# A change to a kernel

A Trainium2 kernel in raw Bass. Each change is traced through the code before it is run; then its result is given, and at the end why.

## The inputs

From the reference program:

~~~python
D_MODEL = 1024
BATCH = 1
SEQ = 512
DEPTH = 1
D_HEAD = 64
NSA_HEADS = 8
NSA_KV_HEADS = 2
NSA_GROUP = NSA_HEADS // NSA_KV_HEADS
D_NSA = NSA_HEADS * D_HEAD
D_KV = NSA_KV_HEADS * D_HEAD
N_BRANCH = 3
N_GATES = NSA_HEADS * N_BRANCH
CMP_BLOCK = 32
CMP_STRIDE = 16
CMP_HIDDEN = 256
SEL_BLOCK = 64
SEL_TOPK = 16
WINDOW = 512
Q_BLOCK = 64
GMLP_GROUPS = 8
GMLP_GROUP_DIM = 64
D_GMLP = GMLP_GROUPS * GMLP_GROUP_DIM
CHUNK = 128
D_MIX = D_NSA + D_GMLP
D_PROJ = D_NSA + 6 * D_KV + N_GATES + 2 * D_GMLP
SPLITS = (D_NSA, D_NSA + D_KV, D_NSA + 2 * D_KV, D_NSA + 3 * D_KV, D_NSA + 4 * D_KV, D_NSA + 5 * D_KV, D_NSA + 6 * D_KV, D_NSA + 6 * D_KV + N_GATES)
REL_BUCKETS = 32
REL_MAX_DIST = 128
D_FF = 2816
CONV_WIDTH = 3
EPS = 1e-6
NEG_INF = -1e30
FORCED_SCORE = 1e4
_first_inputs = first_inputs
_narrow_inputs = first_inputs
CHUNK_2 = 64
QBLOCK = 128
PLE_DIM = 256
N_BRANCH_2 = 4
GDN_HEADS = 4
GDN_HEAD_DIM = 128
GDN_WIDTH = GDN_HEADS * GDN_HEAD_DIM
GDN_CONV = 4
def setup_inputs(seed=0):
    out = dict(first_inputs(seed))
    for name, value in second_inputs(seed + 1).items():
        if name != "x":
            out[name + "_2"] = value
    for name, value in third_inputs(seed + 2).items():
        if name != "x":
            out[name + "_3"] = value
    return out
def setup_inputs(seed=0):
    import zlib
    import numpy as np
    out = dict(_drawn_inputs(seed))
    spreads = {}
    factors = {'q_norm': 3.35,
     'k_norm_cmp': 6.739,
     'k_norm_slc': 4.752,
     'k_norm_win': 4.772,
     'cmp_b1_k': 8.0,
     'dt_bias_2': 3.95,
     'ctx_3': 8.0,
     'c_ctx_3': 6.907,
     'b_ada_3': 8.0,
     'attn_norm_w_3': 8.0,
     'q_norm_w_3': 8.0,
     'kv_norm_w_3': 8.0,
     'w_uq_3': 8.0,
     'w_ukv_3': 8.0,
     'lambda_q1_3': 8.0,
     'lambda_k1_3': 8.0,
     'lambda_q2_3': 8.0,
     'lambda_k2_3': 8.0,
     'subln_w_3': 29.269,
     'w_out_3': 2.673,
     'ffn_norm_w_3': 8.0,
     'router_w_3': 3.185,
     'router_b_3': 56.843,
     'w1_3': 3.167,
     'b1_3': 50.243,
     'w2_3': 3.01,
     'b2_3': 200.0}
    for name, (base, spread) in spreads.items():
        noise = np.random.default_rng([zlib.crc32(name.encode()), seed]).standard_normal(out[name].shape)
        drawn = base * np.exp(spread * noise) if base else spread * noise
        out[name] = jnp.asarray(drawn.astype(out[name].dtype))
    for name, factor in factors.items():
        out[name] = (out[name] * factor).astype(out[name].dtype)
    return out
~~~

## The kernel

This version passes the check below. Parts that the changes do not touch are left out, as marked.

~~~python
import math
from contextlib import ExitStack, contextmanager
import numpy as np
import concourse.bass as bass
from concourse import mybir
F32 = mybir.dt.float32
F32R = mybir.dt.float32r
I32 = mybir.dt.int32
U32 = mybir.dt.uint32
ALU = mybir.AluOpType
ACT = mybir.ActivationFunctionType
AX_X = mybir.AxisListType.X
P = 128
T = 512
TT = T // P
D = 1024
KD = D // P
BANK = 512
# ... lines 19 to 21 left out
NSA_HEADS, NSA_GROUPS, DH = 8, 2, 64
CMP_BLOCK, CMP_STRIDE, CMP_HIDDEN = 32, 16, 256
NCMP = (T - CMP_BLOCK) // CMP_STRIDE + 1
CMP_PAIRS = CMP_BLOCK * DH // P
REL_BUCKETS, REL_MAX_DIST = 32, 128
STRIP = T + 3 * P
# ... lines 28 to 37 left out
TA = T + CTX
DIFF_HEADS, MLA_HEADS = 4, 4
LAM_INIT = 0.8 - 0.6 * math.exp(0.0)
# ... lines 41 to 44 left out
    def __init__(self, nc, ctx, dram):
        self.nc, self.ctx, self.dram = nc, ctx, dram
        self.psum = ctx.enter_context(nc.psum_tensor("psum", [P, 8 * BANK], F32))
        self.byte_of = {}
    @contextmanager
    def tensor(self, name, shape, dtype=F32):
        with self.nc.sbuf_tensor(name, shape, dtype) as t:
            self.byte_of[t.name] = self.nc.sbuf_base - 4 * math.prod(shape[1:])
            yield t
    def keep(self, name, shape, dtype=F32):
        return self.ctx.enter_context(self.tensor(name, shape, dtype))
    def over(self, name, ap, shape):
        at = self.byte_of[ap.tensor.name] + 4 * ap.offset
        return self.nc.alloc_sbuf_tensor_at(name, shape, F32R, offset=at)
    def bank(self, n, width=BANK):
        return self.psum[:, n * BANK:n * BANK + width]
    def c(self, name):
        at, n = CONST_AT[name]
        return self.const[:, at:at + n]
    def p(self, name, n=None):
        at, width = PARAM_AT[name]
# ... lines 66 to 70 left out
            def sb(what, shape, dtype=F32):
                return ctx.enter_context(self.tensor(f"{name}_{what}", shape, dtype))
            def sem(what):
                sems.append(nc.alloc_semaphore(f"{name}_{what}"))
                return sems[-1]
# ... lines 76 to 79 left out
    def __init__(self, eng, sem):
        self.eng, self.sem, self.n = eng, sem, 0
    def then(self, instruction):
        self.n = self.n + 1
        instruction.then_inc(self.sem, 1)
    def settle(self):
        self.eng.wait_ge(self.sem, self.n)
    def do(self, instruction):
        self.then(instruction)
        self.settle()
def wait_apart(eng, sem, count, passed):
    eng.wait_ge(sem, count)
    eng.sem_inc(passed, 1)
def at(ap, n):
    if isinstance(n, int):
        return ap[:, n, :]
    return ap[:, bass.ds(n, 1), :].rearrange("p a n -> p (a n)")
# ... lines 97 to 121 left out
    pairs, grid = DH // 4, 64
# ... lines 123 to 145 left out
    half = REL_BUCKETS // 2
# ... lines 147 to 150 left out
    rows = np.zeros((P, SKEW), np.float32)
    rows[bucket, np.arange(SKEW)] = dist >= 0
    rows[REL_BUCKETS] = dist < 0
    return rows
def places(named):
    found, n = {}, 0
    for name, a in named.items():
        found[name] = (n, a.shape[1])
        n += a.shape[1]
    return found, n
CONST_AT, CONST_N = places(constants())
# ... lines 162 to 170 left out
PARAM_AT, PARAM_N = {}, 0
# ... lines 172 to 174 left out
def feature_norm(k, name, groups, matrix, scale, eps, shift=None, memory=()):
    nc = k.nc
    results = [o for _, out, _ in groups for o in out]
# ... lines 178 to 183 left out
        squared, summed, rooted, turned, scaled, shifted, stored = (
            sem(x) for x in ("squared", "summed", "rooted", "turned", "scaled", "shifted", "results_stored"))
# ... lines 186 to 188 left out
                def _(sp):
                    for n, place in enumerate(memory):
                        sp.wait_ge(scaled, n + 1)
                        sp.dma_start(place, results[n]).then_inc(stored, 16)
                    sp.wait_ge(stored, 16 * len(memory))
# ... lines 194 to 234 left out
    rows = G * parts
# ... lines 236 to 241 left out
        squared, summed, rooted, cleared, picked, turned, spread, scaled = (sem(x) for x in (
            "squared", "summed", "rooted", "rows_cleared", "columns_picked", "turned", "spread", "scaled"))
        with nc.Block() as block:
            @block.gpsimd
            def _(pool):
                pool.memset(rstd[:, :], 0.0).then_inc(cleared, 1)
                pool.tensor_copy(column[:, :].rearrange("p (n m) -> p n m", n=rows),
                                 k.c("ident")[:, 0:rows].unsqueeze(2).broadcast_to([P, rows, P // parts])).then_inc(picked, 1)
# ... lines 250 to 289 left out
    def __init__(self, leading, rest):
        self.leading, self.rest = leading, rest
class Section:
    def __init__(self, weights, units, kc, source, finish, engine, chunks=4, width=T, by_tokens=False, rows=P, spent=False, split=True):
        self.weights, self.units, self.kc, self.source = weights, units, kc, source
        self.finish, self.engine, self.chunks = finish, engine, chunks
        self.width, self.by_tokens, self.rows, self.spent = width, by_tokens, rows, spent
# ... lines 297 to 306 left out
        lo, hi = self.cuts[c]
# ... lines 308 to 311 left out
    pairs = (units - 1) // 2
# ... lines 313 to 317 left out
        pairs = 0
# ... lines 319 to 329 left out
        landed0.append([list(x) for x in lands])
# ... lines 331 to 344 left out
        apart = {}
# ... lines 346 to 418 left out
            def take(eng, q, s, u, slot, turn):
                for j in range(s.chunks):
                    eng.wait_ge(ready[slot], turn * s.chunks + done0[q][slot] + j + 1)
                    s.finish(eng, u * s.chunks + j, k.bank(4 * slot + j, s.width)[0:s.rows, :]).then_inc(emptied[slot], 1)
# ... lines 423 to 474 left out
def activates_to(dst, func, bias=None):
# ... lines 476 to 478 left out
        return eng.activation(at(dst, n), ps, func, bias=col(bias, n))
    return finish
def head_copies(dst, src):
    return [(dst[h * DH:(h + 1) * DH, h, :], src[h * DH:(h + 1) * DH, :]) for h in range(2)]
class Unit:
    def __init__(self, products, keys, bias, gate, tiles, out, group, opens, closes):
        self.products, self.keys, self.bias, self.gate = products, keys, bias, gate
        self.tiles, self.out, self.group, self.opens, self.closes = tiles, out, group, opens, closes
def attention(k, name, rounds, copies, units, results, padded=(), gating=False, joined=False):
    nc = k.nc
    sequence = [u for slot in range(2) for u in units(slot)]
    N = len(sequence)
    U = N // 2
    wide = max(u.keys for u in sequence) > BANK
    score_buffers, turn_buffers = (2, 1) if wide else (4, 2)
    keys_max = max(u.keys for u in sequence)
    G = max(u.group for u in sequence) + 1
    n_copies = len(copies(0, 0))
    LAG = 2 if wide else 3
    AHEAD = LAG + 1
    def group(n):
        return (n // U) * G + sequence[n].group
# ... lines 501 to 505 left out
    with k.stage(name) as (sb, sem):
        masked_sb = sb("masked", [P, AHEAD, keys_max])
        probs = sb("probs", [P, AHEAD, keys_max])
        top, total, inverse = (sb(x, [P, AHEAD]) for x in ("top", "total", "inverse"))
        diag = sb("diag", [P, AHEAD, P])
        turned_sb = sb("turned", [P, 2, -(-keys_max // P) * P])
        scored, masked, exped, inverted, weighed, turned, copied, taken, passed, cleared = (sem(x) for x in (
            "scores_ready", "scores_masked", "probs_ready", "sums_inverted", "weights_ready",
            "probs_turned", "probs_copied", "results_taken", "waits_passed", "padding_cleared"))
        staged, summed = ([sem(f"{x}{slot}") for slot in range(2)] for x in ("operands_staged", "values_summed"))
        def scores_bank(n, keys):
            at = n % score_buffers * (4 // score_buffers) * BANK
            return k.psum[:, at:at + keys]
# ... lines 519 to 521 left out
        def out_bank(g):
            return k.psum[:, (6 + g % 2) * BANK:(6 + g % 2) * BANK + P]
# ... lines 524 to 529 left out
        with nc.Block() as block:
            @block.gpsimd
            def _(pool):
                for place in padded:
                    pool.memset(place, 0.0).then_inc(cleared, 1)
# ... lines 535 to 608 left out
                            dve.tensor_scalar(diag[:, b, :], k.c("ident"), inverse[:, b:b + 1], u.gate,
                                              ALU.mult, ALU.mult).then_inc(weighed, 1)
# ... lines 611 to 621 left out
            def _(act):
                def body(i):
                    for step in range(N + LAG):
                        if step < N:
                            u, b = sequence[step], step % AHEAD
                            if step >= AHEAD:
                                act.wait_ge(turned, i * N + step - AHEAD + 1)
                            act.wait_ge(masked, i * N + step + 1)
                            act.activation(probs[:, b, 0:u.keys], masked_sb[:, b, 0:u.keys], ACT.Exp, scale=-1.0,
                                           bias=top[:, b:b + 1], accum_out=total[:, b:b + 1]).then_inc(exped, 1)
                        v = step - LAG
                        if v in copied_units:
                            u, c = sequence[v], copy_of(v)
                            b = c % 2
                            if c >= 2:
                                act.wait_ge(summed[(c - 2) // (C // 2)], i * (C // 2) + (c - 2) % (C // 2) + 1)
                            act.wait_ge(turned, i * N + v + 1)
                            rows = max(keys for _, keys, _ in u.tiles)
# ... lines 640 to 645 stand in the diff
        landed = sem("inputs_landed")
        with nc.Block() as block:
            @block.sync
            def _(sp):
                sp.dma_start(k.x[:, :, :], k.dram["xT"].rearrange("(k p) t -> p k t", p=P)).then_inc(landed, 16)
                sp.dma_start(k.param[:, :], k.dram["params"]).then_inc(landed, 16)
                sp.wait_ge(landed, 48)
            @block.scalar
            def _(act):
                act.dma_start(k.const[:, :], k.dram["consts"]).then_inc(landed, 16)
def bias_strips(k, strips):
    nc = k.nc
    rows = P
    skewed = nc.dram_tensor("bias_skewed", (NSA_HEADS, P * (SKEW + 1)), F32, kind="Internal").ap()
    with k.stage("strips") as (sb, sem):
        bias = sb("rel_bias", [rows, NSA_HEADS])
# ... lines 662 to 664 left out
        landed, filled, spreaded, ready, copied, back = (sem(x) for x in (
# ... lines 666 to 718 left out
            def _(sp):
                for dst, src in pairs:
                    sp.dma_start(dst, src).then_inc(moved, 16)
                sp.wait_ge(moved, 16 * len(pairs))
def compress(k, raw_kc, raw_vc, k_cmp, v_cmp):
    nc = k.nc
    N = NSA_GROUPS * NCMP
    with k.stage("compress") as (sb, sem):
        pairs = [sb(f"pairs_{x}", [P, NSA_GROUPS, T]) for x in "kv"]
# ... lines 728 to 733 left out
        cleared, placed, hidden, kept, turned, gelued, outs, copied, last_landed = (sem(x) for x in (
            "ends_cleared", "blocks_ready", "hidden_ready", "hidden_kept", "hidden_turned", "hidden_gelued", "outputs_ready",
            "outputs_copied", "second_weights_landed"))
        raw_landed, landed = ([sem(f"{x}_{y}_landed") for y in "kv"] for x in ("pairs", "weights"))
        raws = (raw_kc, raw_vc)
        with nc.Block() as block:
# ... lines 740 to 752 left out
            def _(pool):
                for n in range(2):
                    pool.memset(pairs[n][:, :, T - 1:T], 0.0).then_inc(cleared, 1)
# ... lines 756 to 781 left out
            def _(dve):
                for n in range(2):
                    dve.wait_ge(raw_landed[n], 16 * 2 * NSA_GROUPS)
                    for j in range(CMP_PAIRS):
                        dve.tensor_scalar(blocks[n][:, j, :].rearrange("p (g n) -> p g n", g=NSA_GROUPS),
                                          pairs[n][:, :, 2 * j:2 * j + CMP_STRIDE * (NCMP - 1) + 1:CMP_STRIDE],
                                          k.p(f"cmp_pe_{'kv'[n]}")[:, j:j + 1], None, ALU.add).then_inc(placed, 1)
# ... lines 789 to 791 left out
                dve.wait_ge(outs, 1)
                dve.tensor_copy(k_cmp[:, :, :].rearrange("p g n -> p (g n)"), k.bank(0, N)).then_inc(copied, 1)
                for g in range(NSA_GROUPS):
                    dve.wait_ge(outs, 2 + g)
                    dve.tensor_copy(v_cmp[0:NCMP, g, :], k.psum[0:NCMP, (1 + g) * BANK:(1 + g) * BANK + DH]
                                    ).then_inc(copied, 1)
            @block.scalar
            def _(act):
                for n in range(2):
                    for c in range(2):
                        b = 2 * n + c
                        act.wait_ge(turned, b + 1)
# ... lines 804 to 841 stand in the diff
    with k.stage("sgu") as (sb, sem):
        w = sb("w", [P, G, P])
        gain = sb("gain", [P, T])
        b = sb("b", [P, G // 2, P])
# ... lines 846 to 850 left out
        landed, masked, squared, rooted, turned, scaled, mixed, biased, gated = (sem(x) for x in (
            "inputs_landed", "w_masked", "v_squared", "v_rooted", "rstd_ready", "v_scaled", "z_ready", "z_biased",
            "results_ready"))
        with nc.Block() as block:
            @block.sync
            def _(sp):
                sp.dma_start(w[:, :, :], k.dram["sgu_wT"].rearrange("j (g i) -> j g i", g=G)).then_inc(landed, 16)
                sp.dma_start(gain[:, :], k.dram["sgu_norm"][0:1, :].broadcast_to([P, T])).then_inc(landed, 16)
# ... lines 859 to 903 left out
    units = FF_CHUNKS
# ... lines 905 to 911 left out
        gate = sb("gate", [P, 2, T])
        hidden = sb("hidden", [P, 2, T])
        landed, masked, split, ready, based, tapped, silued, timed, kept, done = ([sem(f"{x}{i}") for i in range(2)] for x in (
            "weights_landed", "weights_masked", "weights_split", "sums_ready", "last_tap", "taps_added", "gate_ready",
            "hidden_ready", "hidden_masked", "unit_done"))
# ... lines 917 to 1054 left out
        summed, centered = sem("summed"), sem("centered")
        with k.nc.Block() as block:
            @block.tensor
            def _(pe):
                for m, s in enumerate(srcs):
                    last = pe.matmul(k.bank(0), k.c("ones"), s, start=(m == 0), stop=(m == n - 1))
                last.then_inc(summed, 1)
            @block.vector
            def _(dve):
                dve.wait_ge(summed, 1)
                for s in srcs:
                    dve.scalar_tensor_tensor(s, k.bank(0), -1.0 / (n * P), s, ALU.mult, ALU.add).then_inc(centered, 1)
# ... lines 1067 to 1076 left out
        gate = sb("gate", [P, 2, T])
        part = sb("part", [P, 2, T])
        landed, masked, split, ready, opened, timed, added = ([sem(f"{x}{i}") for i in range(2)] for x in (
            "weights_landed", "weights_masked", "weights_split", "sums_ready", "gate_ready", "gated", "added"))
# ... lines 1081 to 1161 left out
def rates(k, raw, g, beta, log_f):
    nc = k.nc
    H, F = GDN_HEADS, 8
    W = H + F
    with k.stage("rates") as (sb, sem):
        bias = sb("bias", [P, 2 * H + F])
        y, mag, e, s, s2, p = (sb(x, [P, TT, W]) for x in ("y", "mag", "e", "s", "s2", "p"))
        rate = sb("rate", [P, H])
        landed, biased, exped, own, other = (sem(x) for x in (
            "biases_landed", "y_ready", "exp_ready", "vector_steps", "scalar_steps"))
        with nc.Block() as block:
            @block.sync
            def _(sp):
                sp.dma_start(bias[:, :], k.dram["rate_biases"][0:1, :].broadcast_to([P, 2 * H + F])).then_inc(landed, 16)
# ... lines 1176 to 1211 left out
        summed, copied, moved, filled = (sem(x) for x in ("sums_ready", "rows_copied", "rows_moved", "ones_filled"))
        with nc.Block() as block:
            @block.tensor
            def _(pe):
                for n in range(TT):
                    last = pe.matmul(k.psum[0:H, n * P:T], log_f[:, n, :], k.c("upto")[:, 0:T - n * P],
                                     start=(n == 0), stop=(n == TT - 1))
                last.then_inc(summed, 1)
            @block.vector
            def _(dve):
                dve.wait_ge(summed, 1)
                dve.tensor_copy(row[:, 0, :], k.psum[0:H, 0:T]).then_inc(copied, 1)
                dve.tensor_scalar(row[:, 1, :], k.psum[0:H, 0:T], -1.0, None, ALU.mult).then_inc(copied, 1)
            @block.gpsimd
            def _(pool):
                pool.memset(f_query[:, :, :], 1.0).then_inc(filled, 1)
                pool.memset(f_key[:, :, :], 1.0).then_inc(filled, 1)
# ... lines 1229 to 1237 left out
    nc, pairs = k.nc, 4
    M = 4
    first = [0, BANK, 2 * BANK, BANK + 3 * P]
# ... lines 1241 to 1244 left out
        qs, ks, vs = sb("q", [P, 2, 2, T]), sb("k", [P, 2, T]), sb("v", [P, 2, TT, P])
        mag, soft, att = (sb(x, [P, 2, COLS]) for x in ("mag", "softplus", "att"))
        scored, absed, exped, logged, added, soft_ready, summed, weighed, valued, cleared = (sem(x) for x in (
            "scores_ready", "magnitudes", "exps", "logs", "softplus_added", "softplus_ready", "sums_ready",
            "weights_ready", "values_summed", "padding_cleared"))
        staged, taken = ([sem(f"{x}{slot}") for slot in range(2)] for x in ("operands_staged", "results_taken"))
# ... lines 1251 to 1260 left out
            def _(pool):
                pool.memset(qs[:, :, :, :], 0.0).then_inc(cleared, 1)
# ... lines 1263 to 1343 left out
                    def take(slot):
                        dve.wait_ge(valued, i * M + 2 * slot + 2)
                        dst = at(out, 2 * i + slot)
                        dve.tensor_tensor(dst, k.bank(6 + slot), dst, ALU.mult).then_inc(taken[slot], 1)
# ... lines 1348 to 1362 left out
        def sb(what, shape):
            return ctx.enter_context(k.tensor(f"fox_{what}", shape, F32))
# ... lines 1365 to 1388 left out
def delta_rule(k, qkv, g, beta, out):
# ... lines 1390 to 1419 left out
            def mask(name):
                return k.c(name)[:, 0:P].unsqueeze(1).broadcast_to([P, H, P])
# ... lines 1422 to 1585 left out
    with k.stage("delta_scan") as (sb, sem):
# ... lines 1587 to 1591 left out
        N = T // C
        with nc.Block() as block:
            @block.gpsimd
            def _(pool):
                pool.memset(state[:, 0, :, :], 0.0).then_inc(cleared, 1)
# ... lines 1597 to 1687 left out
            def _(dve):
                for out, a, b in triples:
                    dve.tensor_tensor(out, a, b, ALU.mult).then_inc(done, 1)
# ... lines 1691 to 1693 left out
        def sb(what, shape, stack=ctx):
            return stack.enter_context(k.tensor(f"second_{what}", shape, F32))
# ... lines 1696 to 1728 left out
            def _(sp):
                sp.dma_start(per_layer[:, :, :], k.dram["pT"].rearrange("(c p) t -> p c t", p=P)).then_inc(landed, 16)
                sp.wait_ge(landed, 16)
# ... lines 1732 to 1741 left out
        def sb(what, shape):
            return ctx.enter_context(k.tensor(f"second_{what}", shape, F32))
# ... lines 1744 to 1765 left out
                def _(dve):
                    for n in range(4):
                        dve.tensor_tensor(wide[:, n, pad:pad + T], wide[:, n, pad:pad + T], lin[:, n, :],
                                          ALU.mult).then_inc(opened_, 1)
                @block.gpsimd
                def _(pool):
                    pool.memset(wide[:, :, 0:pad], 0.0).then_inc(cleared, 1)
# ... lines 1773 to 1802 left out
def lay_out_second(i, a, p):
# ... lines 1804 to 1812 left out
    gates = units_of(w[:, 7696:], 1)
# ... lines 1814 to 1822 left out
def modulation(k, mod):
    nc = k.nc
    with ExitStack() as ctx:
# ... lines 1826 to 1832 left out
        with k.stage("ada_turn") as (sb, sem):
            turned, biased = sem("turned"), sem("biased")
            with nc.Block() as block:
                @block.tensor
                def _(pe):
                    for n in range(6 * KD):
                        last = pe.transpose(k.psum[:, 2 * n:2 * n + 2], rows[:, n * P:(n + 1) * P], k.c("ident")[0:2, 0:2])
                    last.then_inc(turned, 1)
                @block.vector
                def _(dve):
# ... lines 1843 to 1849 stand in the diff
        own, summed, exped = sem("vector_steps"), sem("sums_ready"), sem("exps_ready")
        lam = k.p("lambdas")
        with nc.Block() as block:
            @block.vector
            def _(dve):
                step = Steps(dve, own)
                step.then(dve.tensor_tensor(prod[:, 0:1], lam[:, 0:1], lam[:, 1:2], ALU.mult))
                step.then(dve.tensor_tensor(prod[:, 1:2], lam[:, 2:3], lam[:, 3:4], ALU.mult))
                for n, (part, stream, weight) in enumerate(((1, 0, "attn_norm_w"), (1, 1, "attn_norm_w"), (4, 0, "ffn_norm_w"))):
                    step.then(dve.scalar_tensor_tensor(gains[:, n, :], mod[:, part * KD:(part + 1) * KD, stream], 1.0,
                                                       k.p(weight), ALU.add, ALU.mult))
# ... lines 1861 to 1867 stand in the diff
                pe.matmul(k.bank(0, 2), k.c("ones"), prod[:, :], start=True, stop=True).then_inc(summed, 1)
            @block.scalar
            def _(act):
                act.wait_ge(summed, 1)
                act.activation(exps[:, :], k.bank(0, 2), ACT.Exp).then_inc(exped, 1)
def rotate(k, name, pairs):
    nc = k.nc
    with k.stage(name) as (sb, sem):
        turn, keep = sb("turned", [P, 2, T]), sb("kept", [P, 2, T])
        swapped, own, done = sem("swapped"), sem("vector_steps"), sem("rotated")
        with nc.Block() as block:
            @block.tensor
            def _(pe):
                for n, (_, x) in enumerate(pairs):
                    if n >= 2:
                        pe.wait_ge(own, 2 * (n - 1))
                    pe.matmul(k.bank(n % 2), k.c("rope_swap"), x, start=True, stop=True).then_inc(swapped, 1)
            @block.vector
            def _(dve):
                for n, (out, x) in enumerate(pairs):
                    dve.wait_ge(swapped, n + 1)
                    if n >= 2:
                        dve.wait_ge(done, n - 1)
                    dve.tensor_tensor(turn[:, n % 2, :], k.bank(n % 2), k.c("rope_sin"), ALU.mult).then_inc(own, 1)
# ... lines 1892 to 1898 stand in the diff
            return stack.enter_context(k.tensor(f"third_{what}", shape, F32))
        dq, dk, dv = sb("dq", [P, 4, T]), sb("dk", [P, 4, TA]), sb("dv", [P, TA // P, 4 * P])
        cq, ckv, kr = sb("cq", [P, 2, T]), sb("ckv", [P, 1, TA]), sb("kr", [P, 1, TA])
        zeros = sb("zeros", [P, TA])
        with ExitStack() as inputs:
            hc = sb("ctx_normed", [P, KD, CTX], inputs)
            with ExitStack() as raw:
                cx = sb("ctx", [P, KD, CTX], raw)
                with k.stage("ctx_in") as (sb2, sem):
# ... lines 1908 to 1910 left out
                        def _(sp):
                            sp.dma_start(cx[:, :, :], d["ctxT"].rearrange("(k p) t -> p k t", p=P)).then_inc(landed, 16)
                            sp.wait_ge(landed, 16)
                        @block.gpsimd
                        def _(pool):
                            pool.memset(zeros[:, :], 0.0).then_inc(cleared, 1)
# ... lines 1917 to 1938 left out
            ], room={"parts": [mix]})
        rotate(k, "rope_diff", [(dq[:, n, :], dq[:, n, :]) for n in range(4)]
               + [(dk[:, n, CTX:TA], dk[:, n, CTX:TA]) for n in range(4)] + [(kr[:, 0, CTX:TA], kr[:, 0, CTX:TA])])
        halves = [(0, BANK), (BANK, TA)]
        feature_norm(k, "latent_norm", [([cq[:, n, :] for n in range(2)], [cq[:, n, :] for n in range(2)],
# ... lines 1944 to 1962 stand in the diff
        kn, mv = dk, dv
        def queries(eng, n, ps):
            return eng.activation(qn[:, n, :] if n < 4 else qr[:, n - 4, :], ps, ACT.Copy, scale=scale)
        def shifted(finish, first):
            return lambda eng, n, ps: finish(eng, n + first, ps)
        project(k, "proj3b", [
# ... lines 1969 to 1972 left out
            Section(d["w3_uk"], 1, 1, ckv[:, :, CTX:TA], lambda eng, n, ps: eng.activation(kn[:, n, CTX:TA], ps, ACT.Copy),
                    "scalar"),
            Section(d["w3_uv"], 1, 1, ckv, lambda eng, n, ps: eng.activation(mv[:, n, :], ps, ACT.Copy), "scalar",
                    chunks=3, by_tokens=True),
            Section(d["w3_uv"], 1, 1, ckv[:, :, 3 * P:TA], lambda eng, n, ps: eng.activation(mv[:, 3 + n, :], ps, ACT.Copy),
# ... lines 1978 to 1999 stand in the diff
    tokens_of = table[P:(B + 1) * P, :].rearrange("(b p) one -> b (p one)", p=P)
    with k.stage("route") as (sb, sem):
        top, ids = sb("top", [P, TT, 8]), sb("ids", [P, TT, 8], U32)
        idf, neg = sb("ids_f", [P, TT, 8]), sb("neg", [P, TT])
        ex, total, inv = sb("exps", [P, TT, K]), sb("total", [P, TT]), sb("inverse", [P, TT])
# ... lines 2005 to 2010 left out
        own, exped, ranked, started, ended, mapped, filled, scattered, loaded, cast, turned = (sem(x) for x in (
# ... lines 2012 to 2064 left out
            def _(act):
                act.wait_ge(own, 12)
                for t in range(TT):
                    act.activation(ex[:, t, :], top[:, t, 0:K], ACT.Exp, bias=neg[:, t:t + 1],
                                   accum_out=total[:, t:t + 1]).then_inc(exped, 1)
# ... lines 2070 to 2104 left out
            def _(sp):
                sp.wait_ge(own, 12)
                sp.dma_start(tokens_of, fill[:, :]).then_inc(filled, 16)
                sp.wait_ge(scattered, 16 * TT * K)
                sp.dma_start(row_i[:, :], tokens_of).then_inc(loaded, 16)
def experts(k, rows, row_of, block_expert, bias_parts, results):
    nc, d = k.nc, k.dram
    UNITS, HALVES, LOADS, LEADING = 4, 12, 6, 4
    HALF, WIDE = 2 * P, KD // 2 * BANK
    INVERSE = 1.0 / SWIGLU_ALPHA
    SILU_LIMIT = SWIGLU_ALPHA * LIMIT / (1.0 + math.exp(-SWIGLU_ALPHA * LIMIT))
    with k.stage("experts") as (sb, sem):
# ... lines 2117 to 2158 left out
        with nc.Block() as block:
# ... lines 2160 to 2273 left out
                    def mask(h):
                        act.wait_ge(landed[h], b * 16 + 16)
                        act.wait_ge(consumed, b * HALVES + h + HALVES - LEADING + 1)
                        act.copy(leading[h % LEADING], place(ring, h)).then_inc(masked, 1)
# ... lines 2278 to 2317 left out
            def _(dve):
# ... lines 2319 to 2368 left out
                for u in range(UNITS):
                    dve.tensor_tensor(pick[0:2 * UNITS, u, :], k.c("ident")[0:2 * UNITS, 2 * u:2 * u + 1].broadcast_to([2 * UNITS, P]),
                                      k.c("ident")[0:2 * UNITS, 2 * u + 1:2 * u + 2].broadcast_to([2 * UNITS, P]),
                                      ALU.add).then_inc(picked, 1)
                split_x(0, 0)
                blocks(dve, body)
def third_block(k):
    nc, d = k.nc, k.dram
    with ExitStack() as ctx:
# ... lines 2378 to 2389 stand in the diff
                        mod[:, bass.ds(n + first, 1), 0:1].rearrange("p a b -> p (a b)")
                    return eng.scalar_tensor_tensor(at(k.x, n), ps, g, at(k.x, n), ALU.mult, ALU.add)
                return finish
            project(k, "out3", [Section(d["w_out_3"], 2, KD, mix, gated_residual(2 * KD), "vector", spent=True)])
# ... lines 2394 to 2396 left out
        gate = sb("gate", [P, TT, TOP_K])
        dest = sb("dest", [P, TT, TOP_K], I32)
        by_expert = sb("gate_by_expert", [EXPERTS, T])
        rows = nc.dram_tensor("token_rows", (T + 1, D), F32, kind="Internal").ap()
        results = nc.dram_tensor("expert_rows", ((SLOTS_MAX + 2) * P, D), F32, kind="Internal").ap()
        residual = nc.dram_tensor("residual_kept", (P, KD * T), F32, kind="Internal").ap()
        bias_parts = nc.dram_tensor("bias_parts", (EXPERTS, 2 * 4, BANK), F32, kind="Internal").ap()
        with ExitStack() as routing:
            row_of = sb("row_of", [P, SLOTS_MAX + 2], I32, routing)
            block_expert = sb("block_expert", [1, SLOTS_MAX + 3], I32, routing)
            with ExitStack() as deciding:
                logits, bias = sb("logits", [P, TT, EXPERTS], F32, deciding), sb("router_b", [P, EXPERTS], F32, deciding)
# ... lines 2409 to 2418 left out
def token_rows(k, rows, bias, bias_parts, residual):
    nc = k.nc
    with k.stage("token_rows") as (sb, sem):
        by_token, zero = sb("by_token", [P, TT, D]), sb("zero", [1, D])
        b1, b1_leading, b1_rest = sb("b1", [P, BANK]), sb("b1_leading", [P, BANK], F32R), sb("b1_rest", [P, BANK], F32R)
        turned, copied, cleared, stored, b1_landed, b1_raised, b1_masked, b1_split = (sem(x) for x in (
# ... lines 2425 to 2464 left out
def combine(k, results, gate, dest, by_expert, mod, residual):
    nc = k.nc
    with k.stage("combine") as (sb, sem):
# ... lines 2468 to 2472 left out
        N = TT * TOP_K
        with nc.Block() as block:
            @block.sync
            def _(sp):
                sp.dma_start(b2[:, :], k.dram["b2_3"]).then_inc(landed, 16)
                sp.dma_start(k.x[:, :, :].rearrange("p k t -> p (k t)"), residual).then_inc(back, 16)
# ... lines 2479 to 2594 left out
def kernel(**inputs):
# ... lines 2596 to 2599 left out
    dram = {n: nc.dram_tensor(f"in_{n}", v.shape, F32, kind="ExternalInput").ap() for n, v in arrays.items()}
    dram["out"] = nc.dram_tensor("out", (D, T), F32, kind="ExternalOutput").ap()
# ... lines 2602 to 2604 left out
~~~

## The check

Each version is built for the chip and then run in the instruction-level simulator with its race detector on. The run must end, and the outputs must be finite and agree with the reference within bounds. A version can fail by a data race, a semaphore race, a deadlock, NaN or inf, wrong values, a read of memory that it has not written, or a refusal by the build. The simulator fills memory that was never written with NaN and refuses most reads of bytes that still belong to an earlier tile.

## Change 1, to the kernel above

~~~diff
--- before.py
+++ after.py
@@ -640,6 +640,173 @@
                             act.copy(turned_sb[0:rows, b, 0:len(u.tiles) * P],
                                      turned_bank(v)[0:rows, 0:len(u.tiles) * P]).then_inc(copied, 1)
                 loop(act, body)
+class Pair:
+    def __init__(self, products, keys, biases, gate, tiles, outs, group, opens, closes):
+        self.products, self.keys, self.biases, self.gate = products, keys, biases, gate
+        self.tiles, self.outs, self.group, self.opens, self.closes = tiles, outs, group, opens, closes
+def paired_attention(k, name, pairs, results, joined=False, apart=False):
+    nc = k.nc
+    NP = len(pairs)
+    wide = max(u.keys for u in pairs) > BANK
+    LAG, HELD = (1, 1) if wide else (2, 2)
+    DEEP = LAG + 1
+    keys_max = max(u.keys for u in pairs)
+    moves = [(p, hs) for p in range(NP) for hs in (((0,), (1,)) if apart else ((0, 1),))]
+    per = len(moves) // NP
+    groups = []
+    for p, hs in moves:
+        g = pairs[p].group[hs[0]]
+        if g not in groups:
+            groups.append(g)
+    def group(e):
+        p, hs = moves[e]
+        return groups.index(pairs[p].group[hs[0]])
+    with k.stage(name) as (sb, sem):
+        masked_sb = sb("masked", [P, DEEP, 2, keys_max])
+        probs = sb("probs", [P, DEEP, 2, keys_max])
+        top, total, inverse = (sb(x, [P, DEEP, 2]) for x in ("top", "total", "inverse"))
+        diag = sb("diag", [P, DEEP, 2, P])
+        turned_sb = sb("turned", [P, 2, 2 * BANK])
+        scored, masked, exped, inverted, gated, weighed, turned, copied, summed, taken, passed = (sem(x) for x in (
+            "scores_ready", "scores_masked", "probs_ready", "sums_inverted", "inverses_gated", "weights_ready", "probs_turned",
+            "probs_copied", "values_summed", "results_taken", "waits_passed"))
+        def scores_bank(p, h, keys):
+            first = (2 * h if wide else 2 * (p % HELD) + h) * BANK
+            return k.psum[:, first:first + keys]
+        def turned_at(h):
+            return (4 + (h if not (apart or joined) else 0)) * BANK
+        def out_bank(g):
+            return k.psum[:, (6 + g % 2) * BANK:(6 + g % 2) * BANK + P]
+        with nc.Block() as block:
+            @block.tensor
+            def _(pe):
+                def scores(p):
+                    u = pairs[p]
+                    if p >= HELD:
+                        pe.wait_ge(masked, 2 * (p - HELD + 1))
+                    last = {}
+                    for m, (lefts, rights) in enumerate(u.products):
+                        for lo in range(0, u.keys, BANK):
+                            hi = min(lo + BANK, u.keys)
+                            for h in range(2):
+                                last[h] = pe.matmul(scores_bank(p, h, u.keys)[:, lo:hi], lefts[h], rights[h][:, lo:hi],
+                                                    start=(m == 0), stop=(m == len(u.products) - 1))
+                    for h in range(2):
+                        last[h].then_inc(scored, 1)
+                def turn(e):
+                    p, hs = moves[e]
+                    u, b = pairs[p], p % DEEP
+                    pe.wait_ge(weighed, p + 1)
+                    if e:
+                        pe.wait_ge(copied, e)
+                    for h in hs:
+                        for n, (lo, keys, _) in enumerate(u.tiles):
+                            last = pe.matmul(k.psum[0:keys, turned_at(h) + n * P:turned_at(h) + (n + 1) * P],
+                                             probs[:, b, h, lo:lo + keys], diag[:, b, h, :],
+                                             start=(not joined or (h == 0 and n % (BANK // P) == 0)),
+                                             stop=(not joined or h == 1), skip_group_check=joined)
+                    last.then_inc(turned, 1)
+                def values(e):
+                    p, hs = moves[e]
+                    u, g = pairs[p], group(e)
+                    pe.wait_ge(copied, e + 1)
+                    if u.opens and g >= 2:
+                        pe.wait_ge(taken, g - 1)
+                    for n, (_, keys, of) in enumerate(u.tiles):
+                        for h in hs if not joined else (0,):
+                            at_h = 0 if apart or joined else h * BANK
+                            last = pe.matmul(out_bank(g)[u.outs[h][0]:u.outs[h][1], :], of[h],
+                                             turned_sb[0:keys, e % 2, at_h + n * P:at_h + (n + 1) * P],
+                                             start=(u.opens and n == 0), stop=(u.closes and n == len(u.tiles) - 1))
+                    last.then_inc(summed, 1)
+                for step in range(NP + LAG + 1):
+                    if step < NP:
+                        scores(step)
+                    v, w = step - LAG, step - LAG - 1
+                    if apart:
+                        if 0 <= v < NP:
+                            turn(2 * v)
+                        if 0 <= w:
+                            values(2 * w + 1)
+                        if 0 <= v < NP:
+                            turn(2 * v + 1)
+                            values(2 * v)
+                    else:
+                        if 0 <= v < NP:
+                            turn(v)
+                        if 0 <= w:
+                            values(w)
+            @block.vector
+            def _(dve):
+                def mask(p):
+                    u, b = pairs[p], p % DEEP
+                    for h in range(2):
+                        if p >= DEEP:
+                            dve.wait_ge(exped, 2 * (p - DEEP) + h + 1)
+                        wait_apart(dve, scored, 2 * p + h + 1, passed)
+                        dve.tensor_tensor_reduce(masked_sb[:, b, h, 0:u.keys], scores_bank(p, h, u.keys), u.biases[h],
+                                                 -1.0, 3.0e38, ALU.add, ALU.min, top[:, b, h:h + 1]).then_inc(masked, 1)
+                def weigh(p):
+                    u, b = pairs[p], p % DEEP
+                    dve.wait_ge(exped, 2 * p + 2)
+                    dve.reciprocal(inverse[:, b, :], total[:, b, :]).then_inc(inverted, 1)
+                    dve.wait_ge(inverted, p + 1)
+                    if u.gate is not None:
+                        dve.tensor_tensor(inverse[:, b, :], inverse[:, b, :], u.gate, ALU.mult).then_inc(gated, 1)
+                        dve.wait_ge(gated, p + 1)
+                    if p >= DEEP:
+                        dve.wait_ge(turned, per * (p - DEEP + 1))
+                    dve.tensor_tensor(diag[:, b, :, :], k.c("ident").unsqueeze(1).broadcast_to([P, 2, P]),
+                                      inverse[:, b, :].unsqueeze(2).broadcast_to([P, 2, P]), ALU.mult).then_inc(weighed, 1)
+                def take(e):
+                    p, hs = moves[e]
+                    if not pairs[p].closes:
+                        return
+                    dve.wait_ge(summed, e + 1)
+                    dve.tensor_copy(results(pairs[p].group[hs[0]]), out_bank(group(e))).then_inc(taken, 1)
+                for step in range(NP + LAG + 2):
+                    if step < NP:
+                        mask(step)
+                    x = step - LAG - 1 if apart else step - LAG - 2
+                    if apart and 0 <= x < NP:
+                        take(2 * x)
+                    v = step if wide else step - 1
+                    if 0 <= v < NP:
+                        weigh(v)
+                    if 0 <= x < NP:
+                        take(2 * x + 1 if apart else x)
+            @block.scalar
+            def _(act):
+                def exp(p, h):
+                    u, b = pairs[p], p % DEEP
+                    if p >= DEEP:
+                        act.wait_ge(turned, per * (p - DEEP + 1))
+                    act.wait_ge(masked, 2 * p + h + 1)
+                    act.activation(probs[:, b, h, 0:u.keys], masked_sb[:, b, h, 0:u.keys], ACT.Exp, scale=-1.0,
+                                   bias=top[:, b, h:h + 1], accum_out=total[:, b, h:h + 1]).then_inc(exped, 1)
+                def copy(e):
+                    p, _ = moves[e]
+                    u = pairs[p]
+                    if e >= 2:
+                        act.wait_ge(summed, e - 1)
+                    act.wait_ge(turned, e + 1)
+                    rows, n = max(keys for _, keys, _ in u.tiles), len(u.tiles) * P
+                    if apart or joined:
+                        act.copy(turned_sb[0:rows, e % 2, 0:n], k.psum[0:rows, 4 * BANK:4 * BANK + n]).then_inc(copied, 1)
+                    else:
+                        act.copy(turned_sb[0:rows, e % 2, :].rearrange("p (h n) -> p h n", h=2)[:, :, 0:n],
+                                 k.psum[0:rows, 4 * BANK:6 * BANK].rearrange("p (h n) -> p h n", h=2)[:, :, 0:n]
+                                 ).then_inc(copied, 1)
+                for step in range(NP + LAG):
+                    v = step - LAG
+                    if step < NP:
+                        exp(step, 0)
+                    if v >= 0:
+                        copy(per * v)
+                    if step < NP:
+                        exp(step, 1)
+                    if v >= 0 and apart:
+                        copy(2 * v + 1)
 def load_inputs(k):
     nc = k.nc
     with k.stage("inputs") as (sb, sem):
@@ -804,38 +971,26 @@
                         act.activation(hid[n][:, c, :], k.bank(2 + b, N), ACT.Gelu_apprx_tanh,
                                        bias=k.p(f"cmp_b1_{'kv'[n]}", c)).then_inc(gelued, 1)
 def sparse_attention(k, q, k_cmp, v_cmp, k_slc, k_win, v_both, gates, strips, out):
-    for g in range(NSA_GROUPS):
-        with ExitStack() as ctx:
-            def sb(what, shape):
-                return ctx.enter_context(k.tensor(f"nsa{g}_{what}", shape, F32))
-            qs = sb("q", [P, 2, 2, T])
-            strip = sb("strip", [P, 2, 2, STRIP])
-            def copies(i, slot, g=g):
-                pair, h = 2 * g + slot, 4 * g + 2 * slot
-                return [*head_copies(qs[:, slot, :, :], at(q, pair)), (strip[:, slot, :, :], strips[:, h:h + 2, :])]
-            def units(slot, g=g):
-                found = []
-                for t in range(TT):
-                    keys = (t + 1) * P
-                    lo = 3 * P - t * P
-                    for h in range(2):
-                        query = qs[:, slot, h, t * P:(t + 1) * P]
-                        gate = gates[:, t, 4 * g + 2 * slot + h, :]
-                        first = lo + CMP_BLOCK - 1
-                        found.append(Unit([(query, k_cmp[:, g, :])], NCMP,
-                                          strip[:, slot, h, first:first + CMP_STRIDE * (NCMP - 1) + 1:CMP_STRIDE],
-                                          gate[:, 0:1], [(0, NCMP, v_cmp[0:NCMP, g, :])],
-                                          (h * DH, (h + 1) * DH), t, True, False))
-                        for b, keys_of in ((1, k_slc), (2, k_win)):
-                            found.append(Unit([(query, keys_of[:, g, 0:keys])], keys, strip[:, slot, h, lo:lo + keys],
-                                              gate[:, b:b + 1],
-                                              [(n * P, P, v_both[:, n, (b - 1) * P + g * DH:(b - 1) * P + (g + 1) * DH])
-                                               for n in range(t + 1)],
-                                              (h * DH, (h + 1) * DH), t, False, b == 2))
-                return found
-            def results(i, t, g=g):
-                return at(out, 2 * g + i)[:, t * P:(t + 1) * P]
-            attention(k, f"nsa{g}", 2, copies, units, results, padded=[qs[:, :, :, :]])
+    pairs = []
+    for n in range(NSA_HEADS // 2):
+        g, head = n // 2, 2 * n
+        halves = [slice(h * DH, (h + 1) * DH) for h in range(2)]
+        for t in range(TT):
+            keys = (t + 1) * P
+            lo = 3 * P - t * P
+            queries = [q[half, n, t * P:(t + 1) * P] for half in halves]
+            outs = [(h * DH, (h + 1) * DH) for h in range(2)]
+            first = lo + CMP_BLOCK - 1
+            places = [(n, t)] * 2
+            pairs.append(Pair([(queries, [k_cmp[half, g, :] for half in halves])], NCMP,
+                              [strips[:, head + h, first:first + CMP_STRIDE * (NCMP - 1) + 1:CMP_STRIDE] for h in range(2)],
+                              gates[:, t, head:head + 2, 0], [(0, NCMP, [v_cmp[0:NCMP, g, :]] * 2)], outs, places, True, False))
+            for b, keys_of in ((1, k_slc), (2, k_win)):
+                pairs.append(Pair([(queries, [keys_of[half, g, 0:keys] for half in halves])], keys,
+                                  [strips[:, head + h, lo:lo + keys] for h in range(2)], gates[:, t, head:head + 2, b],
+                                  [(m * P, P, [v_both[:, m, (b - 1) * P + g * DH:(b - 1) * P + (g + 1) * DH]] * 2)
+                                   for m in range(t + 1)], outs, places, False, b == 2))
+    paired_attention(k, "nsa", pairs, lambda at_: out[:, at_[0], at_[1] * P:(at_[1] + 1) * P])
 def spatial_gate(k, u, v, out):
     nc = k.nc
     G, chunks = 8, T // P
@@ -1843,7 +1998,7 @@
                     dve.wait_ge(turned, 1)
                     dve.tensor_tensor(mod[:, :, :], k.psum[:, 0:12 * KD].rearrange("p (n c) -> p n c", c=2),
                                       k.p("b_ada").unsqueeze(2).broadcast_to([P, 6 * KD, 2]), ALU.add).then_inc(biased, 1)
-def third_columns(k, mod, gains, subln, minus_lam):
+def third_columns(k, mod, gains, subln, signs):
     nc = k.nc
     with k.stage("third_columns") as (sb, sem):
         prod, exps, diff = sb("products", [P, 2]), sb("exps", [P, 2]), sb("difference", [P, 1])
@@ -1861,7 +2016,8 @@
                 step.then(dve.tensor_scalar(subln[:, :], k.p("subln_w"), 1.0 - LAM_INIT, None, ALU.mult))
                 dve.wait_ge(exped, 1)
                 step.do(dve.tensor_tensor(diff[:, :], exps[:, 1:2], exps[:, 0:1], ALU.subtract))
-                step.do(dve.tensor_scalar(minus_lam[:, :], diff[:, :], -LAM_INIT, None, ALU.add))
+                step.do(dve.tensor_scalar(signs[:, 1:2], diff[:, :], -LAM_INIT, None, ALU.add))
+                step.then(dve.memset(signs[:, 0:1], 1.0))
             @block.tensor
             def _(pe):
                 pe.wait_ge(own, 2)
@@ -1892,7 +2048,7 @@
                     dve.tensor_tensor(keep[:, n % 2, :], x, k.c("rope_cos"), ALU.mult).then_inc(own, 1)
                     dve.wait_ge(own, 2 * n + 2)
                     dve.tensor_tensor(out, turn[:, n % 2, :], keep[:, n % 2, :], ALU.add).then_inc(done, 1)
-def mixers(k, mod, gains, subln, minus_lam, mix):
+def mixers(k, mod, gains, subln, signs, mix):
     nc, d = k.nc, k.dram
     with ExitStack() as ctx:
         def sb(what, shape, stack=ctx):
@@ -1944,19 +2100,12 @@
                                          [k.p("q_norm_w", n) for n in range(2)])], k.c("ones"), 1.0 / 256, "eps")
         feature_norm(k, "latent_kv_norm", [([ckv[:, 0, a:b]], [ckv[:, 0, a:b]], [k.p("kv_norm_w")]) for a, b in halves],
                      k.c("ones"), 1.0 / P, "eps")
-        with ExitStack() as heads:
-            qs, ks, vs = sb("diff_q", [P, 2, 2, T], heads), sb("diff_k", [P, 2, TA], heads), sb("diff_v", [P, 2, TA // P, P], heads)
-            def copies(i, slot):
-                head = 2 * i + slot
-                cols = slice(head * P, (head + 1) * P) if isinstance(i, int) else bass.ds(head * P, P)
-                return [*head_copies(qs[:, slot, :, :], at(dq, head)), (ks[:, slot, :], at(dk, head)),
-                        (vs[:, slot, :, :], dv[:, :, cols])]
-            def units(slot):
-                return [Unit([(qs[:, slot, m, t * P:(t + 1) * P], ks[:, slot, :])], TA, zeros[:, :],
-                             minus_lam[:, :] if m else 1.0, [(n * P, P, vs[:, slot, n, :]) for n in range(TA // P)],
-                             (0, P), t, m == 0, m == 1) for t in range(TT) for m in range(2)]
-            attention(k, "diff", DIFF_HEADS, copies, units, lambda i, t: at(mix, i)[:, t * P:(t + 1) * P],
-                      padded=[qs[:, :, :, :]], joined=True)
+        halves = [slice(h * DH, (h + 1) * DH) for h in range(2)]
+        pairs = [Pair([([dq[half, head, t * P:(t + 1) * P] for half in halves], [dk[half, head, :] for half in halves])], TA,
+                      [zeros[:, :]] * 2, signs[:, :],
+                      [(n * P, P, [dv[:, n, head * P:(head + 1) * P]]) for n in range(TA // P)], [(0, P)], [(head, t)] * 2,
+                      True, True) for head in range(DIFF_HEADS) for t in range(TT)]
+        paired_attention(k, "diff", pairs, lambda at_: mix[:, at_[0], at_[1] * P:(at_[1] + 1) * P], joined=True)
         chunk_norms(k, "diff_norm", [(mix[:, n, :], mix[:, n, :], subln[:, :]) for n in range(DIFF_HEADS)], 1, 1.0 / P, "eps")
         scale = (P + DH) ** -0.5
         qn, qr = sb("mla_qn", [P, 4, T]), sb("mla_qr", [P, 2, T])
@@ -1978,22 +2127,17 @@
                     "scalar", chunks=3, by_tokens=True),
         ])
         rotate(k, "rope_mla", [(qr[:, n, :], qr[:, n, :]) for n in range(2)])
-        with ExitStack() as heads:
-            qrs = sb("mla_qrs", [P, 2, 2, T], heads)
-            def copies(i, slot):
-                return head_copies(qrs[:, slot, :, :], qr[:, slot, :])
-            def units(slot):
-                found = []
-                for t in range(TT):
-                    here = slice(t * P, (t + 1) * P)
-                    for h in range(2):
-                        head = 2 * slot + h
-                        found.append(Unit([(qn[:, head, here], kn[:, head, :]), (qrs[:, slot, h, here], kr[:, 0, :])], TA,
-                                          zeros[:, :], 1.0, [(n * P, P, mv[:, n, head * P:(head + 1) * P]) for n in range(TA // P)],
-                                          (0, P), 2 * t + h, True, True))
-                return found
-            attention(k, "mla", 2, copies, units,
-                      lambda i, g: at(mix, 4 + 2 * i + g % 2)[:, (g // 2) * P:(g // 2 + 1) * P], padded=[qrs[:, :, :, :]])
+        pairs = []
+        for slot in range(MLA_HEADS // 2):
+            heads = (2 * slot, 2 * slot + 1)
+            for t in range(TT):
+                here = slice(t * P, (t + 1) * P)
+                pairs.append(Pair([([qn[:, head, here] for head in heads], [kn[:, head, :] for head in heads]),
+                                   ([qr[half, slot, here] for half in halves], [kr[half, 0, :] for half in halves])], TA,
+                                  [zeros[:, :]] * 2, None,
+                                  [(n * P, P, [mv[:, n, head * P:(head + 1) * P] for head in heads]) for n in range(TA // P)],
+                                  [(0, P)] * 2, [(head, t) for head in heads], True, True))
+        paired_attention(k, "mla", pairs, lambda at_: mix[:, 4 + at_[0], at_[1] * P:(at_[1] + 1) * P], apart=True)
 def route(k, logits, gate, dest, row_of, block_expert, gate_by_expert):
     nc, E, K, B = k.nc, EXPERTS, TOP_K, SLOTS_MAX + 1
     table = nc.dram_tensor("row_tokens", ((B + 1) * P, 1), I32, kind="Internal").ap()
@@ -2378,12 +2522,12 @@
         def sb(what, shape, dtype=F32, stack=ctx):
             return stack.enter_context(k.tensor(f"third_{what}", shape, dtype))
         mod, gains = sb("mod", [P, 6 * KD, 2]), sb("gains", [P, 3, KD])
-        subln, minus_lam = sb("subln", [P, 1]), sb("minus_lam", [P, 1])
+        subln, signs = sb("subln", [P, 1]), sb("signs", [P, 2])
         modulation(k, mod)
-        third_columns(k, mod, gains, subln, minus_lam)
+        third_columns(k, mod, gains, subln, signs)
         with ExitStack() as attend:
             mix = sb("mix", [P, KD, T], F32, attend)
-            mixers(k, mod, gains, subln, minus_lam, mix)
+            mixers(k, mod, gains, subln, signs, mix)
             def gated_residual(first):
                 def finish(eng, n, ps):
                     g = mod[:, first + n, 0:1] if isinstance(n, int) else \
~~~

### Trace

1. Hunk list.
 - `Pair` and `paired_attention` are new. Stage tensors are masked, probs, top, total, inverse, diag and turned. Score banks are 0-3, turned banks 4-5, output banks 6-7. There are eleven semaphores.
 - `sparse_attention` builds 4 x 4 x 3 = 48 pairs, with no copies of q or strips.
 - `third_columns`, `mixers` and `third_block`: `minus_lam` [P,1] becomes `signs` [P,2].
 - The diff section has 16 joined pairs with `TA` keys.
 - The mla section has 8 pairs with `apart=True`, and `qrs` is removed.

2. Operands of the half-row products. Does `k_cmp[half, g, :]` hold the right key in each half? The old query came from `head_copies`, which puts rows h*64 onward at the same rows, with the rest zeroed by `padded`. The old product over 128 rows therefore used only keys in rows h*64..h*64+63, which are the rows named now. The same holds for `dk[half]`, `kr[half]` and `k_slc[half]`. Both operands start at partition 0 or 64, which are legal row tile starts. The removed padding has no remaining reader.

3. Row tiles and banks. The Trainium skill's PSUM page warns that writes from different row tiles to one bank collide. For NSA, `2 * (p % HELD) + h` gives p=0 banks 0 and 1, p=1 banks 2 and 3, p=47 banks 2 and 3. Even banks always come from row 0 and odd banks from row 64. For wide, h=0 uses banks 0-1 and h=1 uses 2-3. In mla a 128-row product precedes a 64-row one in the same bank, with three products between them. The two never use two row tiles of one tiling mode on a bank. What remains is a change of mode, which the skill does not list as a collision.

4. Semaphores, narrow (LAG 2, HELD 2, DEEP 3).
 - PE step s: scores(s) waits masked 2(s-1), turn(s-2) waits weighed s-1 and copied s-2, values(s-3) waits copied s-2.
 - DVE step s: mask(s) waits exped 2(s-3)+h+1, weigh(s-1) waits exped 2s and turned s-3, take(s-4) waits summed s-3.
 - ACT step s: exp(s,0) waits turned s-2; copy(s-2) waits summed s-3 and turned s-1; then exp(s,1).
 - s=0: scores, mask and both exps run. s=1: weigh(0) waits exped 2. s=2: turn(0) needs weighed 1, and copy(0) needs turned 1.
 - s=10: copy(8) needs turn(8), which needs weigh(8) from DVE step 9 and exp(8,1) from ACT step 8. No link points forward.
 - The last PE w is 47 at step 50, the last take is step 51 with x=47, and the last copy is step 49.

5. Output reuse in NSA. values(3g) waits taken g-1, and that take is pair 3g-4, done at DVE step 3g, while values(3g) runs at PE step 3g+3. For g=2 it is pair 2, step 6, against step 9. No cycle arises.

6. Wide, joined (LAG 1, HELD 1, DEEP 2). PE scores(s) waits masked 2s. turn(s-1) waits weighed s, made at DVE step s-1 by `v = step if wide`. That weigh waits exped 2s, whose last exp follows copy(s-2), which needs turned s-1 from PE step s-1. At s=1: scores(1) after masked 2, turn(0) after weighed 1, copy(0) after turned 1, exp(1,1), weigh(1). values(s-2) needs taken s-3, given by take(s-4) at DVE step s-1.

7. Wide, apart.
 - PE order is turn(2v), values(2w+1), turn(2v+1), values(2v). Are values issued in index order, as `summed` counts assume? v=0 gives 0; the next step gives 1 and 2; then 3 and 4; the last step gives 15. They are.
 - copy(2v) needs summed 2v-1, reached by values(2w) in the previous step.
 - copy(2v+1) needs summed 2v, reached by values(2w+1), which sits before turn(2v+1).
 - values(2v) with g=2v needs taken 2v-1. take(2(v-1)) is in DVE step v+1, before weigh(v+1), with summed 2v-1 already reached.
 - values(2w+1) needs taken 2w; take(2w-1) ends DVE step w+1. take(15) is at step 9, inside range(10).

8. Buffer reuse. Is `inverse[:, b]` rewritten by the reciprocal before its turned wait? The wait on exped 2p+2 implies exp(p) passed `act.wait_ge(turned, per * (p - DEEP + 1))`, so diag p-DEEP was written and read. `total` is covered by the same chain, and `top` and `masked_sb` by the exped wait in mask. `turned_sb` slot e%2 is protected by summed e-1, and banks 4-5 by `copied, e`. Same-engine reads after writes have waits on `inverted` and `gated`.

9. Accumulation flags.
 - Joined turn: h=0 starts at n=0 (bank 4) and n=4 (bank 5). The other tiles find cleared bits and overwrite, then h=1 adds with no start.
 - NSA turn starts every tile, and no tile accumulates.
 - NSA values: heads open at partitions 0-63 and 64-127 of one bank, interleaved. The skill's zero region is the bank times the quadrants written, so starts for h=1 do not clear h=0. Whether the group check agrees is on unseen code.

10. Unwritten reads. The compressed pair copies rows 0:31 and n=128 from each bank, all written by its one tile for each h. `values` reads `turned_sb[0:31]` at `h * BANK`. At t=3, four tiles fill 512 columns. With two `TA` halves of three chunks each, `TA` is 768, so copies take 768 of 1024. The strip slice ends at 384+31+480+1 = 896 = `STRIP`.

11. Values. The `gates[:, t, head:head+2, b]` columns are those of the old `gate[:, b:b+1]`. `signs` holds 1 and the negative lambda, matching the old 1.0 and `minus_lam`. Mla places 4+head equal 4+2*slot+h. `None` for the gate skips the multiply and its semaphore together. The reduction's arguments and exp's scale of -1 give exp(min(-s)+s), a stable softmax.

12. `step.then(dve.memset(signs[:, 0:1], 1.0))` is unsettled at block end. In `rotate` too, the last `done` increment is unwaited; the stage's exit code is left out. The two columns written are disjoint bytes, read only in later stages.

13. Space. Mla: masked 12288, probs 12288, diag 2048, turned 8192, small 48, total 34864. Before it was 18432+1536+6144+36+8192 = 34340. Growth is 524 bytes. NSA and diff shrink. `halves` is rebound after its last printed use as bounds, and mla reads it as slices.

14. Weighing. No cycle, missing wait or wrong index is found. The riskiest access is the interleaved pair of open groups in one output bank, closed by the per-quadrant zero region, with the 64-row product after the 128-row one in mla next. The forecast is a pass, with leftover doubt about the group check.

Verdict before the run: it passes the check (chance of passing: 83 in 100).

### Result

The version passed the check. It also gave the right result on a Trainium2 chip.

## Why change 1 passed

A near version deadlocked:

~~~text
DeadlockException: Deadlock detected!
simulate(): machine quiescent with 42 timeline(s) still parked — deadlock:
  core 0 I-14357: parked on SemWait { wait: SyncWait { sync_type: semaphore, id: 109, ant_name: Some("mla_results_taken"), wait_mode: sem_ge_imm, wait_value: Some(1), wait_reg: None }, receive_overhead_ns: 29 }
  core 0 I-14645: parked on SemWait { wait: SyncWait { sync_type: semaphore, id: 100, ant_name: Some("mla_scores_ready"), wait_mode: sem_ge_imm, wait_value: Some(7), wait_reg: None }, receive_overhead_ns: 11 }
[cut]
~~~

From that version to this one:

~~~diff
--- before.py
+++ after.py
@@ -768,11 +768,12 @@
                     if step < NP:
                         mask(step)
+                    x = step - LAG - 1 if apart else step - LAG - 2
+                    if apart and 0 <= x < NP:
+                        take(2 * x)
                     v = step if wide else step - 1
                     if 0 <= v < NP:
                         weigh(v)
-                    x = step - LAG - 2
                     if 0 <= x < NP:
-                        for e in range(per * x, per * x + per):
-                            take(e)
+                        take(2 * x + 1 if apart else x)
             @block.scalar
             def _(act):
~~~

The easiest place to break is the output-bank reuse in the mla call, where every move opens its own group. `pe.wait_ge(taken, g - 1)` makes `values(2)` wait for `taken` 1, that is for `take(0)`. With `apart`, PE step 2 issues `values(2)` last, and `scores(3)` comes only in PE step 3.

The near version used `x = step - LAG - 2` for every mode. With LAG 1 its `take(0)` fell in DVE step 3, behind `mask(3)`. The first `wait_apart` of `mask(3)` asks `scored` for 2*3+0+1 = 7, which `scores(3)` must supply. PE waited for the take and DVE for the scores. The message shows both ends: `mla_results_taken` at 1 and `mla_scores_ready` at 7. It prints no engines, but these values match `values(2)` and `mask(3)`.

Here `x = step - LAG - 1 if apart else step - LAG - 2` puts `take(0)` in DVE step 2. It needs `summed` 1, from `values(0)` in PE step 1, so `mask(3)` is no longer ahead of it. The odd move's take ends the same step: `take(1)` raises `taken` to 2 before `values(3)` in PE step 3. The rule comes from the code: in-order streams whose waits form a cycle never finish.

The trace in hindsight. Step 7 decided it: it placed `take(2(v-1))` in DVE step v+1, the same step number as `values(2v)` on PE, and so closed the cycle that the near version met. One number there is false: "take(15) is at step 9, inside range(10)". The DVE loop is `range(NP + LAG + 2)` = range(11), and step 9 is still inside it. Step 14 names the interleaved output groups as the riskiest access and not this take. Step 3 rested on a mode change being absent from the collision list, step 9 on an unseen group check, and step 12 on left-out exit code. The build and both good runs show that none of these harmed this version.

To carry over. When two moves per step reuse output banks in alternation, check for each opening product that the take it waits for stands, on the other engine's stream, before any wait on scores issued after that product.
